# TensorE waits around the odd layer's index-score matmuls and the projection tiles interleaved with and following them

A Trainium2 kernel in raw Bass, reviewed for correctness before it was run.

## The reference

~~~python
import jax, jax.numpy as jnp
from jax import lax
import numpy as np
D_MODEL = 1024
BATCH = 1
SEQ = 1024
DEPTH = 2
DEC_BATCH = 1
DEC_SEQ = 32
PAST_LEN = 512
CHUNK = 64
Q_BLOCK = 128
D_HEAD = 64
H_A = (D_MODEL // 2) // D_HEAD
B_WIDTH = D_MODEL // 2
G_B = 4
B_CHUNK = 128
H_C = (D_MODEL // 2) // D_HEAD
KV_C = max(1, H_C // 4)
H_IDX = 4
D_IDX = 64
TOPK_MAX = 256
D_D = D_MODEL // 2
CONV_W = 3
D_FF = 4 * D_MODEL
N_EVEN = (DEPTH + 1) // 2
N_ODD = DEPTH // 2
EPS = 1e-6
NEG = -1e30
EVEN_SPLITS = (H_A * D_HEAD, H_A * D_HEAD, H_A * D_HEAD, B_WIDTH, B_WIDTH)
ODD_SPLITS = (H_C * D_HEAD, KV_C * D_HEAD, KV_C * D_HEAD, H_IDX * D_IDX, D_IDX, H_IDX, D_D, D_D, D_D)
EVEN_IN = sum(EVEN_SPLITS)
ODD_IN = sum(ODD_SPLITS)
MIX_OUT = H_A * D_HEAD + B_WIDTH
kernel_name = 'hybrid_streaming_encoder_step'
def rms_norm(x, g):
    xf = x.astype(jnp.float32)
    y = xf * lax.rsqrt(jnp.mean(xf * xf, axis=-1, keepdims=True) + EPS)
    return (y * g.astype(jnp.float32)).astype(x.dtype)
def split_cols(z, sizes):
    offs = np.cumsum((0,) + tuple(sizes))
    return [z[..., int(offs[i]):int(offs[i + 1])] for i in range(len(sizes))]
def to_blocks(a):
    b, s = a.shape[:2]
    return jnp.moveaxis(a.reshape((b, s // Q_BLOCK, Q_BLOCK) + a.shape[2:]), 1, 0)
def from_blocks(a):
    nb, b, qb = a.shape[:3]
    return jnp.moveaxis(a, 0, 1).reshape((b, nb * qb) + a.shape[3:])
def stick_breaking(q, k, v, q_pos, k_pos):
    f32 = jnp.float32
    z = jnp.einsum('bqhd,bkhd->bhqk', q.astype(f32), k.astype(f32)) * (D_HEAD ** -0.5)
    mask = k_pos[None, :] < q_pos[:, None]
    log_stay = jnp.where(mask, jax.nn.log_sigmoid(-z), 0.0)
    csum = jnp.cumsum(log_stay, axis=-1)
    after = csum[..., -1:] - csum
    w = jnp.where(mask, jnp.exp(jax.nn.log_sigmoid(z) + after), 0.0)
    return jnp.einsum('bhqk,bkhd->bqhd', w.astype(v.dtype), v)
def dsa_attend(q, qi, wi, q_pos, k, v, ki, k_pos, top_k):
    f32 = jnp.float32
    qk_idx = jnp.einsum('bqhe,bke->bqhk', qi.astype(f32), ki.astype(f32)) * (D_IDX ** -0.5)
    score = jnp.einsum('bqhk,bqh->bqk', jax.nn.relu(qk_idx), wi.astype(f32)) * (H_IDX ** -0.5)
    admissible = (k_pos[None, :] // CHUNK) <= (q_pos[:, None] // CHUNK)
    score = jnp.where(admissible, score, NEG)
    _, idx = lax.top_k(score, top_k)
    gather = jax.vmap(lambda rows, ii: rows[ii])
    k_sel = gather(k, idx)
    v_sel = gather(v, idx)
    sel_ok = (k_pos[idx] // CHUNK) <= (q_pos[None, :, None] // CHUNK)
    b_, nq = q.shape[:2]
    qg = q.reshape(b_, nq, KV_C, H_C // KV_C, D_HEAD)
    logits = jnp.einsum('bqgrd,bqkgd->bqgrk', qg.astype(f32), k_sel.astype(f32)) * (D_HEAD ** -0.5)
    logits = jnp.where(sel_ok[:, :, None, None, :], logits, NEG)
    p = jax.nn.softmax(logits, axis=-1)
    out = jnp.einsum('bqgrk,bqkgd->bqgrd', p.astype(v.dtype), v_sel)
    return out.reshape(b_, nq, H_C, D_HEAD)
def spatial_gate(u, vb, ws, bs, fresh_partial):
    pos = jnp.arange(B_CHUNK)
    causal = (pos[None, :] // CHUNK) <= (pos[:, None] // CHUNK)
    w = ws * causal.astype(ws.dtype)
    b_, t = vb.shape[:2]
    cg = B_WIDTH // G_B
    if fresh_partial:
        vr = vb.reshape(b_, 1, t, G_B, cg)
        w = w[:, :t, :t]
        bias = bs[:, :t]
    else:
        vr = vb.reshape(b_, t // B_CHUNK, B_CHUNK, G_B, cg)
        bias = bs
    mixed = jnp.einsum('gpq,bnqgc->bnpgc', w, vr) + bias.T[:, :, None]
    return u * mixed.reshape(b_, t, B_WIDTH)
def short_conv(cin, conv_w, prev):
    b_, t = cin.shape[:2]
    if prev is None:
        prev = jnp.zeros((b_, CONV_W - 1, D_D), cin.dtype)
    padded = jnp.concatenate([prev, cin], axis=1)
    y = conv_w[0] * padded[:, 0:t]
    for j in range(1, CONV_W):
        y = y + conv_w[j] * padded[:, j:j + t]
    return y, padded[:, t:]
def even_mixer(h, w_in, gq, gk, gb, ws, bs, w_out, past_k=None, past_v=None):
    b_, t = h.shape[:2]
    q, k, v, u, vb = split_cols(h @ w_in, EVEN_SPLITS)
    q = rms_norm(q.reshape(b_, t, H_A, D_HEAD), gq)
    k = rms_norm(k.reshape(b_, t, H_A, D_HEAD), gk)
    v = v.reshape(b_, t, H_A, D_HEAD)
    if past_k is None:
        pos = jnp.arange(t)
        att = from_blocks(lax.map(lambda a: stick_breaking(a[0], k, v, a[1], pos),
                                  (to_blocks(q), pos.reshape(-1, Q_BLOCK))))
    else:
        p = past_k.shape[1]
        att = stick_breaking(q, jnp.concatenate([past_k, k], axis=1),
                             jnp.concatenate([past_v, v], axis=1),
                             p + jnp.arange(t), jnp.arange(p + t))
    u = jax.nn.gelu(u)
    vb = rms_norm(jax.nn.gelu(vb), gb)
    gated = spatial_gate(u, vb, ws, bs, past_k is not None)
    out = jnp.concatenate([att.reshape(b_, t, -1), gated], axis=-1) @ w_out
    return out, k, v, vb
def odd_mixer(h, w_in, gq, gk, conv_w, w_out, past_k=None, past_v=None, past_ki=None, past_conv=None):
    b_, t = h.shape[:2]
    q, k, v, qi, ki, wi, gate_b, gate_c, hd = split_cols(h @ w_in, ODD_SPLITS)
    q = rms_norm(q.reshape(b_, t, H_C, D_HEAD), gq)
    k = rms_norm(k.reshape(b_, t, KV_C, D_HEAD), gk)
    v = v.reshape(b_, t, KV_C, D_HEAD)
    qi = qi.reshape(b_, t, H_IDX, D_IDX)
    if past_k is None:
        pos = jnp.arange(t)
        top_k = min(TOPK_MAX, t // 4)
        att = from_blocks(lax.map(lambda a: dsa_attend(a[0], a[1], a[2], a[3], k, v, ki, pos, top_k),
                                  (to_blocks(q), to_blocks(qi), to_blocks(wi), pos.reshape(-1, Q_BLOCK))))
    else:
        p = past_k.shape[1]
        top_k = min(TOPK_MAX, (p + t) // 4)
        att = dsa_attend(q, qi, wi, p + jnp.arange(t),
                         jnp.concatenate([past_k, k], axis=1),
                         jnp.concatenate([past_v, v], axis=1),
                         jnp.concatenate([past_ki, ki], axis=1),
                         jnp.arange(p + t), top_k)
    conv, new_conv = short_conv(gate_c * hd, conv_w, past_conv)
    out = jnp.concatenate([att.reshape(b_, t, -1), gate_b * conv], axis=-1) @ w_out
    return out, k, v, ki, new_conv
def sq_relu_ffn(h, w1, w2):
    return jnp.square(jax.nn.relu(h @ w1)) @ w2
def setup_inputs(seed: int = 0) -> dict:
    key = jax.random.key(seed)
    ks = iter(jax.random.split(key, 32))
    def nrm(shape, scale=1.0):
        return jax.random.normal(next(ks), shape, jnp.float32) * scale
    def gain(shape):
        return 1.0 + 0.05 * nrm(shape)
    return {
        'x_prompt': nrm((BATCH, SEQ, D_MODEL)),
        'x_sample': nrm((DEC_BATCH, DEC_SEQ, D_MODEL)),
        'cache_a_k': nrm((N_EVEN, DEC_BATCH, PAST_LEN, H_A, D_HEAD)),
        'cache_a_v': nrm((N_EVEN, DEC_BATCH, PAST_LEN, H_A, D_HEAD)),
        'cache_c_k': nrm((N_ODD, DEC_BATCH, PAST_LEN, KV_C, D_HEAD)),
        'cache_c_v': nrm((N_ODD, DEC_BATCH, PAST_LEN, KV_C, D_HEAD)),
        'cache_c_kidx': nrm((N_ODD, DEC_BATCH, PAST_LEN, D_IDX)),
        'state_d_conv': nrm((N_ODD, DEC_BATCH, CONV_W - 1, D_D)),
        'norm_mix_g': gain((DEPTH, D_MODEL)),
        'norm_ffn_g': gain((DEPTH, D_MODEL)),
        'w_in_even': nrm((N_EVEN, D_MODEL, EVEN_IN), D_MODEL ** -0.5),
        'gq_a': gain((N_EVEN, D_HEAD)),
        'gk_a': gain((N_EVEN, D_HEAD)),
        'g_b': gain((N_EVEN, B_WIDTH)),
        'ws_b': nrm((N_EVEN, G_B, B_CHUNK, B_CHUNK), B_CHUNK ** -0.5),
        'bs_b': gain((N_EVEN, G_B, B_CHUNK)),
        'w_out_even': nrm((N_EVEN, MIX_OUT, D_MODEL), MIX_OUT ** -0.5),
        'w_in_odd': nrm((N_ODD, D_MODEL, ODD_IN), D_MODEL ** -0.5),
        'gq_c': gain((N_ODD, D_HEAD)),
        'gk_c': gain((N_ODD, D_HEAD)),
        'conv_w_d': nrm((N_ODD, CONV_W, D_D), CONV_W ** -0.5),
        'w_out_odd': nrm((N_ODD, MIX_OUT, D_MODEL), MIX_OUT ** -0.5),
        'w_ffn1': nrm((DEPTH, D_MODEL, D_FF), D_MODEL ** -0.5),
        'w_ffn2': nrm((DEPTH, D_FF, D_MODEL), D_FF ** -0.5),
    }
def reference(x_prompt, x_sample, cache_a_k, cache_a_v, cache_c_k, cache_c_v, cache_c_kidx, state_d_conv,
              norm_mix_g, norm_ffn_g, w_in_even, gq_a, gk_a, g_b, ws_b, bs_b, w_out_even,
              w_in_odd, gq_c, gk_c, conv_w_d, w_out_odd, w_ffn1, w_ffn2):
    xp, xs = x_prompt, x_sample
    ak_p, av_p, ak_s, av_s, bv_s = [], [], [], [], []
    ck_p, cv_p, ci_p, ck_s, cv_s, ci_s, dc_p, dc_s = [], [], [], [], [], [], [], []
    for i in range(DEPTH):
        j = i // 2
        hp = rms_norm(xp, norm_mix_g[i])
        hs = rms_norm(xs, norm_mix_g[i])
        if i % 2 == 0:
            lw = (w_in_even[j], gq_a[j], gk_a[j], g_b[j], ws_b[j], bs_b[j], w_out_even[j])
            mp, kp, vp, _ = even_mixer(hp, *lw)
            ms, ks_, vs_, vbs = even_mixer(hs, *lw, past_k=cache_a_k[j], past_v=cache_a_v[j])
            ak_p.append(kp); av_p.append(vp)
            ak_s.append(ks_); av_s.append(vs_); bv_s.append(vbs)
        else:
            lw = (w_in_odd[j], gq_c[j], gk_c[j], conv_w_d[j], w_out_odd[j])
            mp, kp, vp, kip, cvp = odd_mixer(hp, *lw)
            ms, ks_, vs_, kis, cvs = odd_mixer(hs, *lw, past_k=cache_c_k[j], past_v=cache_c_v[j],
                                               past_ki=cache_c_kidx[j], past_conv=state_d_conv[j])
            ck_p.append(kp); cv_p.append(vp); ci_p.append(kip); dc_p.append(cvp)
            ck_s.append(ks_); cv_s.append(vs_); ci_s.append(kis); dc_s.append(cvs)
        xp = xp + mp
        xs = xs + ms
        xp = xp + sq_relu_ffn(rms_norm(xp, norm_ffn_g[i]), w_ffn1[i], w_ffn2[i])
        xs = xs + sq_relu_ffn(rms_norm(xs, norm_ffn_g[i]), w_ffn1[i], w_ffn2[i])
    return (xp, xs,
            jnp.stack(ak_p), jnp.stack(av_p), jnp.stack(ak_s), jnp.stack(av_s),
            jnp.stack(bv_s),
            jnp.stack(ck_p), jnp.stack(cv_p), jnp.stack(ci_p),
            jnp.stack(ck_s), jnp.stack(cv_s), jnp.stack(ci_s),
            jnp.stack(dc_p), jnp.stack(dc_s))
_drawn_inputs = setup_inputs
def setup_inputs(seed=0):
    import zlib
    import numpy as np
    out = dict(_drawn_inputs(seed))
    spreads = {}
    factors = {'gq_a': 4.208, 'gq_c': 8.0}
    for name, (base, spread) in spreads.items():
        noise = np.random.default_rng([zlib.crc32(name.encode()), seed]).standard_normal(out[name].shape)
        drawn = base * np.exp(spread * noise) if base else spread * noise
        out[name] = __import__('jax').numpy.asarray(drawn.astype(out[name].dtype))
    for name, factor in factors.items():
        out[name] = (out[name] * factor).astype(out[name].dtype)
    return out
~~~

## The kernel before

This version passed the check below.

Parts that the change does not touch are left out, as marked.

~~~python
from contextlib import ExitStack
import concourse.bass as bass
from concourse import mybir
F32 = mybir.dt.float32
F32R = mybir.dt.float32r
BF16 = mybir.dt.bfloat16
I32 = mybir.dt.int32
ALU = mybir.AluOpType
ACT = mybir.ActivationFunctionType
P = 128
D = 1024
KT = D // P
TP, TS = 1024, 32
NT = TP + TS
NTT = 9
NCH, CH = 3, NT // 3
FF = 4096
PAST = 512
PT = PAST // P
HD = 64
NH = 8
EPS = 1e-6
NEG = -1e30
SC_UP = 2.0 ** 24
BIG = 2.0 ** 100
QC = 512
UN = 2048
EQ, EK, EV, EU, EVB = 0, 4, 8, 12, 16
OQ, OK, OV, OKI, OB, OC, OH = 0, 4, 5, 8, 9, 13, 17
NZ = 21
ODD_UNITS = [(896, 196), (768, 128), (0, 256), (256, 256), (512, 256),
             (1604, 256), (1860, 256), (2116, 256), (2372, 256), (1092, 256), (1348, 256)]
U_EIN, U_EOUT, U_F0, U_OIN, U_OOUT, U_F1 = 0, 10, 14, 46, 57, 61
J_N0 = 0
J_EIN = 1
E_UNITS = [0, 2, 4, 7, 9, 11, 13, 16, 22, 25]
E_COLS = [2048, 2304, 1536, 1792, 0, 256, 512, 768, 1024, 1280]
E_SVB, E_SQ, E_RQ, E_SK, E_RK = 6, 15, 18, 24, 27
J_EOUT = J_EIN + 31
J_F0 = J_EOUT + 8
J_OI = J_F0 + 160
J_OIN = J_OI + 3
J_OS = J_OIN + 10
J_OR = J_OIN + 15
J_OOUT = J_OIN + 24
J_F1 = J_OOUT + 8
NCHUNK = FF // 256
TOPK = 256
TOPK_S = (PAST + TS) // 4
SCORE0 = [0, 0, 0] + [sum(P * (b + 1) for b in range(2, n)) for n in range(3, 9)]
SC_S = sum(P * (b + 1) for b in range(2, 8))
def tok(i):
    return i * P, (P if i < 8 else TS)
def build_encoder(nc, dram):
    ctx = ExitStack()
    with ctx:
# ... lines 57 to 59 left out
        def sem(name):
            return ctx.enter_context(nc.semaphore(name))
        ZB = NT * 4
# ... lines 63 to 67 left out
        Z = at("Z", o_z, [P, NZ, NT])
# ... lines 69 to 88 left out
        G_MIX, G_FFN, G_QA, G_KA, G_VB, G_QC, G_KC, G_CW = 0, 16, 32, 33, 34, 38, 39, 40
# ... lines 90 to 110 left out
        PS = ctx.enter_context(nc.psum_tensor("PS", [P, 8, 512], F32))
# ... lines 112 to 116 left out
        spill = nc.dram_tensor("x_spill", [P, KT * NT], F32).ap()
        w_stage = [sem("w_stage0"), sem("w_stage1")]
        w_hi_done = sem("w_hi_done")
        w_split = sem("w_split")
        job_done = sem("job_done")
        set_free = [sem("set_free0"), sem("set_free1")]
# ... lines 123 to 189 left out
        def gemm_in_unit(pe, u, j, widths=(P, P), du=0, dj2=0, blk=None, rhs=lambda k, b: h[:, k, b, :]):
            pe.wait_ge(w_split, u + 1 + du)
            for t, m in enumerate(widths):
                gemm_tile(pe, j + t, u % 2, KT, t * P, 256, m, rhs, dj2,
                          blk if t == 0 else None)
        def pe_ffn(pe, u0, j0, blkh, c0, times):
            pe.wait_ge(w_split, u0 + 1)
            gemm_tile(pe, j0, u0 % 2, KT, 0, 256, P, ffn_h, blk=blkh)
            pe.wait_ge(ss_add, 7 * times)
# ... lines 199 to 204 left out
            def chunk(c, first_up=True, du=0, dj2=0, dh=0):
                u, j = u0 + 2 * c + 1, j0 + 2 + 10 * c
                if first_up:
                    gemm_in_unit(pe, u, j, du=du, dj2=dj2, rhs=ffn_h)
                    u, j = u + 1, j + 2
                pe.wait_ge(w_split, u + 1 + du)
                pe.wait_ge(hid_ready, c0 + 2 * c + 2 + dh)
                for m in range(KT):
# ... lines 213 to 274 left out
        NBLK = [0, 2, 3, 5]
        GAIN = [G_MIX, G_FFN, G_MIX + 8, G_FFN + 8]
# ... lines 277 to 563 left out
        def pe_even_proj(pe):
            def unit(n, *between):
                pe.wait_ge(w_split, U_EIN + n + 1)
                for t in range(2):
                    gemm_tile(pe, J_EIN + E_UNITS[n] + t, n % 2, KT, t * P, 256, P, lambda k, b: h[:, k, b, :],
# ... lines 569 to 659 left out
        STEPS = [(0, [0, 1, 2, 3], 0, P), (1, [0, 1], 0, 2 * P), (1, [2, 3], 0, 2 * P)]
        STEPS += [(b_, [p_], 0, (b_ + 1) * P) for b_ in (2, 3) for p_ in range(4)]
        ONE = len(STEPS)
# ... lines 663 to 666 left out
        NS = len(STEPS)
        ORDER = [0, 1, 2, 3, 8, 4, 5, 6, 7]
# ... lines 669 to 676 left out
        def columns(s):
            b, ps, k0, w = STEPS[s]
            return w if b == 8 else len(ps) * w
        def kept_at(s):
            n = columns(s)
# ... lines 682 to 692 left out
        SCANS = [sum(2 * columns(x) // STEPS[x][3] for x in range(s + 1)) for s in range(NS)]
# ... lines 694 to 718 left out
        def pe_z(pe, s):
# ... lines 720 to 726 left out
            if newest(s):
                for e in range(2):
                    for n in range(len(ps)):
                        mm = pe.matmul(z[:, e, (n + 1) * w - P:(n + 1) * w], dneg_r[:, :], ident_r[:, :],
                                       start=False, stop=True, skip_group_check=True)
# ... lines 732 to 740 left out
                        pe.matmul(z[q, e, 0:TS], Z[r, EQ + p, TP:NT], Z[r, EK + p, TP:NT],
                                  start=True, stop=True, skip_group_check=True)
                    else:
                        mm = pe.matmul(z[q, e, :], Z[r, EQ + p, TP:NT], kpT[r, p, :],
                                       start=True, stop=True, skip_group_check=True)
            if own:
                for p in range(4):
                    for e in range(2):
                        mm = pe.matmul(z[TS * p:TS * p + TS, e, 0:TS], dneg[0:TS, 0:TS], ident[0:TS, 0:TS],
                                       start=False, stop=True, skip_group_check=True)
            mm.then_inc(a_z, 1)
        def pe_w_turns(pe, s, e):
            n = columns(s)
            pe.wait_ge(a_w, s + 1)
            if s >= 1:
                pe.wait_ge(a_pt[e], s)
            for c in range(0, n, P):
                m = min(P, n - c)
                mm = pe.transpose(PS[0:m, 4 + e, c:c + P], sg[s % 5][:, e, c:c + m], ident[:, :])
            mm.then_inc(a_tn[e], 1)
        def pe_w_v(pe, s):
            b, ps, k0, w = STEPS[s]
            pe.wait_ge(a_pt[0], s + 1)
            pe.wait_ge(a_pt[1], s + 1)
            q = ORDER.index(b)
            if q >= 2 and ps[0] == 0 and newest(s):
                pe.wait_ge(a_o, q - 1)
            for n, p in enumerate(ps):
                for kt in range(-(-w // P)):
                    for e in range(2):
                        h0 = (2 * p + e) * HD
                        x = wT[e][:, s % 2, :]
                        if b < 8:
                            x, v = x[:, n * w + kt * P:n * w + (kt + 1) * P], vtok[:, k0 // P + kt, h0:h0 + HD]
                        elif newest(s):
                            x, v = x[0:TS, p * TS:(p + 1) * TS], vtok[0:TS, 8, h0:h0 + HD]
                        else:
                            x, v = x[:, kt * P + p * TS:kt * P + (p + 1) * TS], vpt[:, kt, h0:h0 + HD]
                        m = P if b < 8 else TS
                        mm = pe.matmul(PS[64 * e:64 * e + 64, 6 + q % 2, p * m:(p + 1) * m], v, x,
                                       start=(newest(s) and kt == 0 and (b < 8 or p == 0)),
                                       stop=(k0 == 0 and (kt + 1) * P >= w), skip_group_check=True)
            mm.then_inc(a_pv, 1)
        def w_out(eng, s, e):
            m, n = (TS, P) if columns(s) < P else (P, columns(s))
            eng.wait_ge(a_tn[e], s + 1)
            if s >= 2:
                eng.wait_ge(a_pv, s - 1)
            return wT[e][0:m, s % 2, 0:n], PS[0:m, 4 + e, 0:n]
        def dve_stick(dve, ch):
            for x, y in ((ident_r, ident), (dneg_r, dneg)):
                dve.tensor_copy(x[:, :], y[:, :]).then_inc(a_c, 1)
            for k in range(2):
                for c in (QC, 2 * QC + 2):
                    ch.mark(dve.memset(kept[k][:, :, c:c + 1], 0.0))
            for t in (0, 2):
                dve.wait_ge(b_kt, t + 1)
                dve.tensor_copy(kpT[:, t, :], PS[:, 4 + t, :]).then_inc(b_kr[0], 1)
            ch.sync()
            for it in range(NS + 6):
                if 0 <= it - 3 < NS:
                    dst, src = w_out(dve, it - 3, 1)
                    dve.tensor_copy(dst, src).then_inc(a_pt[1], 1)
                s = it - 5
                if 0 <= s < NS and (s + 1 == NS or STEPS[s + 1][0] != STEPS[s][0]):
                    b = STEPS[s][0]
                    c0, m = tok(b)
                    dve.wait_ge(a_pv, s + 1)
                    dve.tensor_copy(Z[:, EQ:EQ + 4, c0:c0 + m],
                                    PS[:, 6 + ORDER.index(b) % 2, 0:4 * m].rearrange("p (k q) -> p k q", k=4))\
                       .then_inc(a_o, 1)
                if it < NS:
                    b, ps, k0, w = STEPS[it]
                    x, c0 = kept_at(it)
                    if kept_free(it):
                        dve.wait_ge(a_w, kept_free(it))
                    if not newest(it):
                        dve.wait_ge(a_sc, SCANS[it - 1])
                    for e in range(2):
                        dve.wait_ge(a_st, 2 * it + e + 1)
                        for c in range(0, columns(it), w):
                            at_e = x[:, e, c0 + c:c0 + c + w]
                            dve.tensor_tensor_scan(at_e[:, ::-1], zps(it)[:, e, c:c + w][:, ::-1],
                                                   ones[:, 0:1].to_broadcast([P, w]),
                                                   1.0 if newest(it) else x[:, e, c0 + w:c0 + w + 1],
                                                   ALU.mult, ALU.mult).then_inc(a_sc, 1)
        def act_stick(act):
            for t in (1, 3):
                act.wait_ge(b_kt, t + 1)
                act.activation(kpT[:, t, :], PS[:, 4 + t, :], ACT.Copy).then_inc(b_kr[1], 1)
            for it in range(NS + 3):
                if it < NS:
                    n = columns(it)
                    z = zps(it)[:, :, 0:n]
                    act.wait_ge(a_z, it + 1)
                    if it >= 5:
                        act.wait_ge(a_tn[1], it - 4)
                    act.activation(sg[it % 5][:, :, 0:n], z, ACT.Sigmoid).then_inc(a_sg, 1)
                    act.wait_ge(a_sg, it + 1)
                    for e in range(2):
                        act.activation(z[:, e, :], z[:, e, :], ACT.Sigmoid, scale=-1.0).then_inc(a_st, 1)
                if 0 <= it - 3 < NS:
                    dst, src = w_out(act, it - 3, 0)
                    act.activation(dst, src, ACT.Copy).then_inc(a_pt[0], 1)
        def pool_stick(pool):
            for s in range(NS):
                n = columns(s)
                x, c0 = kept_at(s)
                w = sg[s % 5][:, :, 0:n]
                pool.wait_ge(a_sc, SCANS[s])
                pool.tensor_tensor(w, w, x[:, :, c0 + 1:c0 + 1 + n], ALU.mult).then_inc(a_w, 1)
        r2 = lambda name, off, shape, dt=F32: at(name, o_h + off, shape, dt)
        Lb = r2("Lb", 0, [P, 6, D])
        vtc = r2("vtc", 24576, [P, NTT, P])
        ktc = r2("ktc", 29184, [P, NTT, P])
        kpTc = r2("kpTc", 33792, [P, 2, PAST])
        vptc = r2("vptc", 37888, [P, PT, P])
        m01 = r2("m01", 44032, [P, 2, 256])
        sel = Z[:, 6:9, 0:D]
        cinp = r2("cinp", 46080, [P, 4, NT + 4])
        st = r2("st", 63040, [P, 4, 72])
        yc = at("yc", o_z + OC * ZB, [P, NT + 2])
        ytap = at("ytap", o_z + (OC + 2) * ZB, [P, NT + 2])
        zslot = lambda name, s, shape: at(name, o_z + s * ZB, shape)
        qi = zslot("qi", 15, [P, 2, NT])
        kiD = zslot("kiD", 13, [P, NT])
        kipt = zslot("kipt", 14, [P, PT, P])
        kipT = at("kipT", o_z + 14 * ZB + 2112, [P, PAST])
        kitok = zslot("kitok", 17, [P, NTT, HD])
        reach = at("reach", o_z + 6 * ZB, [P, SC_S + PAST + TS], BF16)
        pT = [at(f"pT{i}", o, [P, D]) for i, o in enumerate((o_z + 6 * ZB, o_z + 6 * ZB + 4096,
                                                             o_z + OH * ZB, o_z + OH * ZB + 4096))]
        kS = Z[:, 8, :]
        kip_in, kid_in, kid_cp = sem("kip_in"), sem("kid_in"), sem("kid_cp")
        i_tp, i_rd = sem("i_tp"), sem("i_rd")
        ki_out, out_c = sem("ki_out"), sem("out_c")
        kptc = zslot("kptc", 7, [P, 2, PT, P])
        sel_done = sem("sel_done")
        spread5 = zslot("spread5", 9, [P, 5, P])
        O_SQ = [17, 18, 19, 20, 9]
        r_o = Z[:, 10, :]
        OT = [0, 1, 2, 3, 4, 5, 13, 14, 15, 16, 17, 18, 19, 20, 9, 10, 11, 12]
        OJ = [J_OIN + j for j in (0, 1, 2, 3, 4, 5, 6, 7, 8, 9, 11, 12, 13, 14, 20, 21, 22, 23)]
        cand_set, act_count = sem("cand_set"), sem("act_count")
        c_tp, c_rd = sem("c_tp"), [sem("c_rd_dve"), sem("c_rd_act")]
        ks_in, cp_in, vp_in, cst_in = sem("ks_in"), sem("cp_in"), sem("vp_in"), sem("cst_in")
        cv_done, y_done = sem("cv_done"), sem("y_done")
        cv_tp, cv_rd, out_s = sem("cv_tp"), sem("cv_rd"), sem("out_s")
        c_l, c_m, c_e, c_t, c_pv = (sem(x) for x in ("c_logits", "c_max", "c_exp", "c_turned", "c_pv"))
        c_pt = [sem("c_pt_act"), sem("c_pt_dve")]
        c_r, c_n, c_at = sem("c_recip"), sem("c_norm"), sem("c_at")
        NPAIR = 36
        BLOCKS = [0, 1, 2, 3, 8, 4, 5, 6, 7]
        ROWS = [P] * 6 + [TS]
        SC0 = [SCORE0[b] for b in range(2, 8)] + [SC_S]
        SCN = [P * (b + 1) for b in range(2, 8)] + [PAST + TS]
        ACT_BLOCKS, DVE_BLOCKS = (5, 4, 3), (2, 1, 6, 0)
        def banks(b, n, m):
            return PS[0:m, b:b + 2, :].rearrange("p b n -> p (b n)")[:, 0:n]
        def act_z_evac(act, j0, s0, n, func):
            Zf = Z[:, :, :].rearrange("p s n -> p (s n)")
            with act.Fori(0, n // 2) as i:
                for t in range(2):
                    act.wait_ge(job_done, j0 + t + 1 + i * 2)
                    dst = Zf[:, bass.ds(i * (2 * NT) + (s0 + t) * NT, NT)]
                    act.activation(tri3(dst), psz(j0 + t), func).then_inc(set_free[(j0 + t) % 2], 1)
        def pe_odd_sums(pe):
            pe.wait_ge(set_free[J_OS % 2], J_OS // 2)
            pe.wait_ge(n2_done, 3)
            for c in range(NCH):
                pe.matmul(psz(J_OS)[:, c, :], ones[0:1, :], Z[0:1, s_epsv, c * CH:(c + 1) * CH], start=True, stop=False)
            for t in range(5):
                pe.wait_ge(zsq, 13 + t)
                g = 32 * (t % 4)
                for c in range(NCH):
                    mm = pe.matmul(psz(J_OS)[g:g + 32, c, :], (heads5 if t == 4 else heads)[:, :],
                                   Z[:, O_SQ[t], c * CH:(c + 1) * CH], start=False, stop=(t > 0))
            mm.then_inc(job_done, 1)
        def pe_odd_spread(pe):
            pe.wait_ge(sp4, 2)
            pe.wait_ge(zr, 3)
            for t in range(5):
                j = J_OR + t
                pe.wait_ge(set_free[j % 2], j // 2)
                for c in range(NCH):
                    mm = pe.matmul(psz(j)[:, c, :], spread5[:, t, :], r_o[:, c * CH:(c + 1) * CH], start=True, stop=True)
                mm.then_inc(job_done, 1)
        UNITS = [(bi, t, c, min(512, SCN[bi] - c)) for bi in range(7) for t in range(2) for c in range(0, SCN[bi], 512)]
        GEMM_AT = [1, 4, 7, 10, 13, 16, 19, 21, 23]
        s_mm, s_relu, s_acc = sem("s_logits"), sem("s_relu"), sem("s_acc")
        oi_mm, oi_rd = sem("oi_chunk"), sem("oi_chunk_read")
        def s_banks(n, m, w):
            b0 = 2 * (n % 3)
            return PS[0:m, b0:b0 + 2, 0:w]
        def pe_scores(pe):
            pe.wait_ge(w_split, U_OIN + 3)
            for n, (bi, t, c, w) in enumerate(UNITS):
                if n >= 3:
                    pe.wait_ge(s_acc, 2 * n - 4)
                m = ROWS[bi]
                for e in range(2):
                    r = slice(64 * e, 64 * e + 64)
                    q = qi[r, t, (bi + 2) * P:(bi + 3) * P] if bi < 6 else qi[r, t, TP:NT]
                    if bi < 6:
                        keys = kiD[r, c:c + w]
                    else:
                        keys = kipT[r, :] if c == 0 else kiD[r, TP:NT]
                    mm = pe.matmul(s_banks(n, m, w)[:, e, :], q, keys, start=True, stop=True)
                mm.then_inc(s_mm, 1)
                if n in GEMM_AT:
                    pe_oi_part(pe, GEMM_AT.index(n))
        def pe_oi_part(pe, g):
            c, part = g // 3, g % 3
            if c == 2 and part == 0:
                pe.wait_ge(oi_rd, 1)
            terms = [(k, n, a, b) for k in range(KT) for n, (a, b) in enumerate(((0, 0), (0, 1), (1, 0)))]
            for k, n, a, b in terms[8 * part:8 * part + 8]:
                mm = pe.matmul(PS[:, 6 + c % 2, 0:CH], w_sp[:, U_OIN % 2, a, k * 256:k * 256 + P],
                               h[:, k, b, c * CH:(c + 1) * CH], start=(k == n == 0), stop=(k == KT - 1 and n == 2))
            if part == 2:
                mm.then_inc(oi_mm if c < 2 else job_done, 1)
        def pe_odd(pe):
            hh = lambda k, b: h[:, k, b, :]
            pe.wait_ge(w_split, U_OIN + 1)
            gemm_tile(pe, J_OI, U_OIN % 2, KT, P, 256, 68, hh, blk=3, ks=N2_KS)
            pe_n2_spread(pe)
            gemm_tile(pe, J_OI + 1, U_OIN % 2, KT, 0, 256, P, hh, between=lambda: pe_n2_tail(pe), at_k=2)
            evacuated(pe, J_OI)
            for i in range(NTT):
                c0, m = tok(i)
                mm = pe.transpose(PS[0:m, 7 - i // 7, (i % 7) * 68:(i % 7 + 1) * 68], Z[0:68, OKI, c0:c0 + m],
                                  ident[0:68, 0:68])
            mm.then_inc(i_tp, 1)
            def kip_turns():
                pe.wait_ge(kip_in, 32)
                pe.wait_ge(i_rd, 6)
                for i in range(PT):
                    mm = pe.transpose(PS[:, 6, i * P:(i + 1) * P], kipt[:, i, :], ident[:, :])
                mm.then_inc(i_tp, 1)
            pe.wait_ge(w_split, U_OIN + 2)
            gemm_tile(pe, J_OI + 2, (U_OIN + 1) % 2, KT, 0, 256, P, hh, between=kip_turns)
            evacuated(pe, J_OI + 1)
            evacuated(pe, J_OI + 2)
            pe.wait_ge(kid_in, 16)
            pe.wait_ge(kid_cp, 1)
            pe.wait_ge(i_rd, 7)
            pe_scores(pe)
            pe.wait_ge(s_acc, 2 * len(UNITS))
            gemm_tile(pe, J_OIN + 1, U_OIN % 2, KT, P, 256, P, hh)
            for s in range(1, 5):
                gemm_in_unit(pe, U_OIN + 2 + s, J_OIN + 2 * s)
            pe_odd_sums(pe)
            gemm_in_unit(pe, U_OIN + 7, J_OIN + 11)
            gemm_in_unit(pe, U_OIN + 8, J_OIN + 13)
            pe_odd_spread(pe)
            gemm_in_unit(pe, U_OIN + 9, J_OIN + 20)
            gemm_in_unit(pe, U_OIN + 10, J_OIN + 22)
            evacuated(pe, J_OOUT - 1)
            evacuated(pe, J_OOUT - 2)
            for n in range(6):
                s, b0 = (OV, 4) if n < 3 else (OK, -3)
                for t in range(3):
                    i = (n % 3) * 3 + t
                    c0, m = tok(i)
                    mm = pe.transpose(PS[0:m, b0 + n, t * P:(t + 1) * P], Z[:, s, c0:c0 + m], ident[:, :])
                if n == 2:
                    pe.wait_ge(cst_in, 16)
                    for j in range(2):
                        mm = pe.transpose(PS[:, 6, 3 * P + 4 * j:3 * P + 4 * j + 4], crow[0:4, j, :], ident[0:4, 0:4])
                mm.then_inc(c_tp, 1)
            pe.wait_ge(cp_in, 64)
            for n in range(2):
                for i in range(PT):
                    mm = pe.transpose(PS[:, 7 - 4 * n, i * P:(i + 1) * P], kptc[:, n, i, :], ident[:, :])
                mm.then_inc(c_tp, 1)
            pe.wait_ge(c_rd[0], 5)
            pe.wait_ge(c_rd[1], 6)
            pe.wait_ge(ks_in, 32)
            for it in range(NPAIR + 3):
                if it == 8:
                    pe.wait_ge(cv_done, 6)
                    for n, c in enumerate((NT + 2, TP)):
                        for j in range(2):
                            mm = pe.transpose(PS[0:4, 1, (2 * n + j) * P:(2 * n + j + 1) * P], cinp[:, :, c + j], ident[:, :])
                        mm.then_inc(cv_tp, 1)
                if it < NPAIR:
                    b, p = BLOCKS[it // 4], it % 4
                    g = p // 2
                    c0, m = tok(b)
                    if it >= 1:
                        pe.wait_ge(c_m, 2 * it)
                    if b < 8:
                        for c in range(0, (b + 1) * P, 512):
                            w = min(512, (b + 1) * P - c)
                            for e in range(2):
                                keys = Z[:, OK, :] if g == e else kS
                                r = slice(64 * e, 64 * e + 64)
                                mm = pe.matmul(PS[:, 2 * e + c // 512, 0:w], Z[r, OQ + p, c0:c0 + P], keys[r, c:c + w],
                                               start=True, stop=True)
                                if c + w == (b + 1) * P:
                                    mm.then_inc(c_l, 1)
                    else:
                        for e in range(2):
                            r = slice(64 * e, 64 * e + 64)
                            pe.matmul(PS[0:TS, 2 * e, :], Z[r, OQ + p, TP:NT], kpTc[r, 0 if g == e else 1, :],
                                      start=True, stop=True)
                        for e in range(2):
                            keys = Z[:, OK, :] if g == e else kS
                            r = slice(64 * e, 64 * e + 64)
                            pe.matmul(PS[0:TS, 2 * e + 1, 0:TS], Z[r, OQ + p, TP:NT], keys[r, TP:NT],
                                      start=True, stop=True).then_inc(c_l, 1)
                if 0 <= it - 2 < NPAIR:
                    pe_p_turns(pe, 2 * (it - 2))
                if 0 <= it - 3 < NPAIR:
                    pe_pv(pe, it - 3)
                if 0 <= it - 2 < NPAIR:
                    pe_p_turns(pe, 2 * (it - 2) + 1)
            pe.wait_ge(c_at, 9)
            pe_outproj(pe, U_OOUT, J_OOUT, 4)
        def pe_p_turns(pe, t):
            b, e = BLOCKS[t // 8], t % 2
            pe.wait_ge(c_n, t + 1)
            if t >= 1:
                pe.wait_ge(c_pt[1 - e], (t - 1) // 2 + 1)
            if b < 8:
                for kt in range(b + 1):
                    mm = pe.transpose(PS[:, 4 + kt // 4, (kt % 4) * P:(kt % 4 + 1) * P],
                                      Lb[:, t % 6, kt * P:(kt + 1) * P], ident[:, :])
            else:
                for kt in range(5):
                    w = P if kt < 4 else TS
                    mm = pe.transpose(PS[0:w, 4, kt * TS:(kt + 1) * TS],
                                      Lb[0:TS, t % 6, kt * P:kt * P + w], ident[0:TS, 0:TS])
            mm.then_inc(c_t, 1)
        def pe_pv(pe, i):
            q, b, p = i // 4, BLOCKS[i // 4], i % 4
            g = p // 2
            for e in range(2):
                pe.wait_ge(c_pt[e], i + 1)
            if p == 0 and q >= 2:
                pe.wait_ge(c_at, q - 1)
            if p == 0 and b == 8:
                pe.wait_ge(vp_in, 16)
            n, m = (b + 1, P) if b < 8 else (5, TS)
            for kt in range(n):
                for e in range(2):
                    w = pT[(2 * i + e) % 4]
                    if b < 8:
                        w, v = w[:, kt * P:(kt + 1) * P], vtc[:, kt, g * HD:(g + 1) * HD]
                    elif kt < 4:
                        w, v = w[:, kt * TS:(kt + 1) * TS], vptc[:, kt, g * HD:(g + 1) * HD]
                    else:
                        w, v = w[0:TS, kt * TS:(kt + 1) * TS], vtc[0:TS, 8, g * HD:(g + 1) * HD]
                    mm = pe.matmul(PS[64 * e:64 * e + 64, 6 + q % 2, p * P:p * P + m], v, w,
                                   start=(kt == 0), stop=(kt == n - 1))
            mm.then_inc(c_pv, 1)
        def act_odd(act, ch):
            evacuated(act, J_OI)
            act.activation(kiD[0:64, :], Z[0:64, OKI, :], ACT.Copy).then_inc(kid_cp, 1)
            def oi_chunk(c):
                dst = Z[:, OT[0], c * CH:(c + 1) * CH]
                if c < 2:
                    act.wait_ge(oi_mm, c + 1)
                    act.activation(dst, PS[:, 6 + c, 0:CH], ACT.Copy).then_inc(oi_rd, 1)
                else:
                    act.wait_ge(job_done, J_OIN + 1)
                    act.activation(dst, PS[:, 6, 0:CH], ACT.Copy).then_inc(set_free[J_OIN % 2], 1)
            for n, (bi, t, c, w) in enumerate(UNITS):
                act.wait_ge(s_mm, n + 1)
                x = s_banks(n, ROWS[bi], w)
                act.activation(x, x, ACT.Relu, scale=HD * HD ** -0.5).then_inc(s_relu, 1)
                if n in (8, 17):
                    oi_chunk(n // 9)
            oi_chunk(2)
            act.wait_ge(s_acc, 2 * len(UNITS))
            act.wait_ge(ki_out, 32)
            def count(n):
                act.wait_ge(cand_set, n + 1)
                for bi in ACT_BLOCKS:
                    r = slice(SC0[bi], SC0[bi] + SCN[bi])
                    act.activation(reach[:, r], score[:, r], ACT.Sign, scale=-1.0, bias=bs_[:, n % 2, bi:bi + 1],
                                   accum_out=bs_[:, 2, bi:bi + 1]).then_inc(act_count, 1)
            count(0)
            count(1)
            n = 2
            for t in range(10):
                for _ in range((0, 1, 3, 3, 3, 3, 2, 3, 3, 2)[t]):
                    count(n)
                    n += 1
                if t not in (0, 5):
                    j = OJ[t]
                    act.wait_ge(job_done, j + 1)
                    act.activation(tri3(Z[:, OT[t], :]), psz(j), ACT.Copy).then_inc(set_free[j % 2], 1)
                if t < 5:
                    evacuated(act, OJ[t])
                    act.activation(Z[:, O_SQ[t], :], Z[:, OQ + t, :], ACT.Square).then_inc(zsq, 1)
            for n in range(25, 28):
                count(n)
            act.wait_ge(job_done, J_OS + 1)
            act.activation(tri3(r_o), psz(J_OS), ACT.Sqrt).then_inc(set_free[J_OS % 2], 1)
            for n in range(28, 32):
                count(n)
            for n in range(3):
                i = n * 3
                act.wait_ge(c_tp, 4 + n)
                if n < 2:
                    act.activation(ktc[:, i:i + 3, :], PS[:, n, 0:3 * P].rearrange("p (i d) -> p i d", i=3), ACT.Copy).then_inc(c_rd[1], 1)
                else:
                    act.activation(ktc[:, 6:8, :], PS[:, n, 0:2 * P].rearrange("p (i d) -> p i d", i=2), ACT.Copy).then_inc(c_rd[1], 1)
                    act.activation(ktc[0:TS, 8, :], PS[0:TS, n, 2 * P:3 * P], ACT.Copy).then_inc(c_rd[1], 1)
            for n in range(2):
                act.wait_ge(c_tp, 7 + n)
                act.activation(kpTc[:, n, :], PS[:, 7 - 4 * n, :], ACT.Copy).then_inc(c_rd[1], 1)
            for it in range(NPAIR + 2):
                if it >= 2:
                    pt_out(act, 2 * (it - 2))
                if it < NPAIR:
                    b = BLOCKS[it // 4]
                    m, n = (P, (b + 1) * P) if b < 8 else (TS, PAST + TS)
                    for e in range(2):
                        t = 2 * it + e
                        x = Lb[0:m, t % 6, 0:n]
                        act.wait_ge(c_m, t + 1)
                        act.activation(x, x, ACT.Exp, scale=-1.0, bias=st[0:m, 0, t:t + 1],
                                       accum_out=st[0:m, 1, t:t + 1]).then_inc(c_e, 1)
            act_mix(act, 4, [0, 1, 2, 3, 9, 10, 11, 12], c_at, 9, out_c, 64)
        def pt_out(eng, t):
            b, e = BLOCKS[t // 8], t % 2
            x = pT[t % 4]
            eng.wait_ge(c_t, t + 1)
            if t >= 4:
                eng.wait_ge(c_pv, t // 2 - 1)
            pieces = ((x[:, 0:(b + 1) * P], banks(4, (b + 1) * P, P)),) if b < 8 else \
                     ((x[0:TS, P:P + TS], PS[0:TS, 4, P:P + TS]), (x[:, 0:P], PS[:, 4, 0:P]))
            for dst, src in pieces:
                ins = eng.activation(dst, src, ACT.Copy) if e == 0 else eng.tensor_copy(dst, src)
            ins.then_inc(c_pt[e], 1)
        def dve_odd(dve, ch):
            def out(j, dst, r, m=P):
                dve.wait_ge(job_done, j + 1)
                dve.tensor_tensor(tri3(dst), psz(j)[0:m], tri3(Z[0:m, r, :]), ALU.mult).then_inc(set_free[j % 2], 1)
            dve.wait_ge(n2_done, 3)
            out(J_OI, Z[0:68, OKI, :], s_r, 68)
# ... lines 1184 to 1193 left out
            dve.wait_ge(i_rd, 7)
            for n, (bi, t, c, w) in enumerate(UNITS):
                m = ROWS[bi]
                tile = bi + 2 if bi < 6 else 8
                s = score[0:m, SC0[bi] + c:SC0[bi] + c + w]
                dve.wait_ge(s_relu, n + 1)
                for e in range(2):
                    x, hh = s_banks(n, m, w)[:, e, :], 2 * t + e
                    v = wi[0:m, tile, hh:hh + 1]
                    if hh == 0:
                        dve.tensor_scalar(s, x, v, None, ALU.mult).then_inc(s_acc, 1)
                    else:
                        dve.wait_ge(s_acc, 2 * n + e)
                        dve.scalar_tensor_tensor(s, x, v, s, ALU.mult, ALU.add).then_inc(s_acc, 1)
                if t == 1 and c + w == SCN[bi] and bi < 6:
                    dve.wait_ge(s_acc, 2 * n + 2)
                    ch.link(dve.memset(score[0:64, SC0[bi] + SCN[bi] - 64:SC0[bi] + SCN[bi]], NEG))
            CNT, KV, KEPT, THR, UP, LOW = range(2, 8)
# ... lines 1212 to 1215 left out
            up_ = lambda r: state[:, r, 0:7].bitcast(I32)
            dve.wait_ge(s_acc, 2 * len(UNITS))
            dve.wait_ge(oi_rd, 2)
            ch.mark(dve.memset(f(CNT), 0.0))
# ... lines 1220 to 1291 left out
            LE = CNT
# ... lines 1293 to 1409 left out
        def sp_odd(sp_, weights):
            w = cols(dram["w_in_odd"][0])
            def unit(n):
                c, width = ODD_UNITS[n]
                weights(U_OIN + n, w[:, :, c:c + width], width)
            unit(0)
            unit(1)
# ... lines 1417 to 1465 left out
        CONSTS = 3
        @block.sync
        def _(sp_):
# ... lines 1469 to 1484 left out
            def weights(u, src, width=256, du=0):
                s = u % 2
                if u >= 2:
                    sp_.wait_ge(w_split, u - 1 + du)
                dst = stage_in[s][:, :, 0:width] if src.shape[1] == KT else stage_dn[s]
                sp_.dma_start(dst, src).then_inc(w_stage[s], 16)
# ... lines 1491 to 1535 left out
        def _(pool):
# ... lines 1537 to 1545 left out
            def last_job(u):
                if u < U_EOUT:
                    return J_EIN + E_UNITS[u] + 1
                for u0, j0, n in ((U_EOUT, J_EOUT, 4), (U_OOUT, J_OOUT, 4)):
                    if u0 <= u < u0 + n:
                        return j0 + 2 * (u - u0) + 1
                if U_OIN <= u < U_OOUT:
                    n = u - U_OIN
                    return J_OI + 2 * n + (1 if n in (0, 7, 8) else 6 if n > 8 else 0)
                u0, j0 = (U_F0, J_F0) if u < U_OIN else (U_F1, J_F1)
                n = u - u0
                if n == 0:
# ... lines 1558 to 1561 left out
            def split(u, du=0, ds=0, dj=0):
# ... lines 1563 to 1569 left out
                for q in range(0, UN, 512):
                    pool.wait_ge(w_hi_done, 4 * u + q // 512 + 1 + 4 * du)
                    lo = pool.tensor_tensor(w_sp[:, s, 1, q:q + 512], stage[:, s, q:q + 512],
                                            w_sp[:, s, 0, q:q + 512].bitcast(F32), ALU.subtract)
                lo.then_inc(w_split, 1)
            def split_ffn(u0):
                for n in range(3):
# ... lines 1577 to 1588 left out
            split_ffn(U_F0)
            split(U_OIN)
            pool.wait_ge(n2_sq, 7)
            split(U_OIN + 1)
            for u in range(U_OIN + 2, U_OOUT + 1):
                split(u)
            pool_odd(pool)
# ... lines 1596 to 1693 left out
_INS = ["x_prompt", "x_sample", "cache_a_k", "cache_a_v", "cache_c_k", "cache_c_v", "cache_c_kidx", "state_d_conv",
        "norm_mix_g", "norm_ffn_g", "w_in_even", "gq_a", "gk_a", "g_b", "ws_b", "bs_b", "w_out_even",
        "w_in_odd", "gq_c", "gk_c", "conv_w_d", "w_out_odd", "w_ffn1", "w_ffn2"]
_OUTS = [("y_prompt", (1, TP, D)), ("y_sample", (1, TS, D)),
# ... lines 1698 to 1705 left out
def kernel(**inputs):
# ... lines 1707 to 1712 left out
    for name in _INS:
        a = _np.ascontiguousarray(inputs[name])
        arrays[f"in_{name}"] = a
        dram[name] = nc.dram_tensor(f"in_{name}", a.shape, _mybir.dt.from_np(a.dtype), kind="ExternalInput").ap()
    for name, shape in _OUTS:
        dram[name] = nc.dram_tensor(f"out_{name}", shape, _mybir.dt.float32, kind="ExternalOutput").ap()
# ... lines 1719 to 1722 left out
~~~

## The change

The change shortens two TensorE stalls in the odd layer. The wait for the third input-projection weight unit moves from the head of `pe_scores` to the first `pe_oi_part`, the first place that reads those weights, so the first score units can start before the split is done. After the scores, the first projection tile waits for all but the last score unit, because that unit sits in banks the tile does not write.

~~~diff
--- before.py
+++ after.py
@@ -932,9 +932,8 @@
         def s_banks(n, m, w):
             b0 = 2 * (n % 3)
             return PS[0:m, b0:b0 + 2, 0:w]
         def pe_scores(pe):
-            pe.wait_ge(w_split, U_OIN + 3)
             for n, (bi, t, c, w) in enumerate(UNITS):
                 if n >= 3:
                     pe.wait_ge(s_acc, 2 * n - 4)
                 m = ROWS[bi]
@@ -949,8 +948,10 @@
                 mm.then_inc(s_mm, 1)
                 if n in GEMM_AT:
                     pe_oi_part(pe, GEMM_AT.index(n))
         def pe_oi_part(pe, g):
+            if g == 0:
+                pe.wait_ge(w_split, U_OIN + 3)
             c, part = g // 3, g % 3
             if c == 2 and part == 0:
                 pe.wait_ge(oi_rd, 1)
             terms = [(k, n, a, b) for k in range(KT) for n, (a, b) in enumerate(((0, 0), (0, 1), (1, 0)))]
@@ -984,9 +985,9 @@
             pe.wait_ge(kid_in, 16)
             pe.wait_ge(kid_cp, 1)
             pe.wait_ge(i_rd, 7)
             pe_scores(pe)
-            pe.wait_ge(s_acc, 2 * len(UNITS))
+            pe.wait_ge(s_acc, 2 * len(UNITS) - 2)
             gemm_tile(pe, J_OIN + 1, U_OIN % 2, KT, P, 256, P, hh)
             for s in range(1, 5):
                 gemm_in_unit(pe, U_OIN + 2 + s, J_OIN + 2 * s)
             pe_odd_sums(pe)
~~~

## The check

The check is the build for the chip, then a run in the instruction-level simulator with its race detector on. The run must end, and the outputs must be finite and agree with the reference within bounds. The ways it can end:

A. it passes
B. a data race: two accesses to the same memory (SBUF, PSUM or DRAM) that nothing orders, a PSUM bank conflict among them
C. a semaphore race: a wait that different increments can meet, or an increment or clear that is not ordered with a wait and can change what the wait sees
D. deadlock or hang: instructions wait on each other for ever, whether the build finds the cycle, the simulator stops, or the run times out
E. NaN or inf turns up in an output or on the way
F. wrong values: finite, but they differ from the reference by more than the check allows
G. a read of memory that was never written or still holds another tile's data, or an access out of bounds
H. the build refuses the kernel: no space, an operand or instruction that the hardware rules do not allow, or a check of the builder such as low-precision accumulation
I. the chip stops the program with an error

## The review, before the run

**Moved `w_split` wait.** `U_OIN` is 46, so unit 48 is split into `w_sp` set 0. Its first reader is `pe_oi_part(pe, 0)`, called after unit n=1. The wait `pe.wait_ge(w_split, U_OIN + 3)` now stands directly before those matmuls. Later parts and `gemm_tile(pe, J_OIN + 1, U_OIN % 2, ...)` follow in PE order.

Score units 0 and 1 now run ahead of that wait, but they read only `qi` and `kiD`. These are covered by `evacuated(pe, J_OI + 1)`, `evacuated(pe, J_OI + 2)`, `kid_in`, `kid_cp` and `i_rd >= 7`. Pool's split of unit 48 needs only earlier PE jobs (`last_job(U_OIN)` is `J_OI + 1`), so no cycle appears. The `score` buffer's location is not shown; an overlay that relied on the old wait is possible but unlikely.

**Ring of score banks.** The widths 384, 512, 640, 768, 896, 1024 and 544 give 1+1+2+2+2+2+2 = 12 chunks, and two `t` give 24 units. `s_acc` ends at 48. Inside the loop, `s_acc >= 2n-4` covers unit n-3, the previous user of the same two banks. This is unchanged.

**Shortened wait.** The new value is 46, so units 0 to 22 have been read. Unit 21 used banks 0-1, unit 22 banks 2-3 and unit 23 banks 4-5. `J_OI` is 200 and `J_OIN` is 203, so the first tile is job 204, set 0. Three chunks of 352 fp32 take three banks; two sets fill banks 0-5, presumably 0-2 and 3-5. Job 204 therefore touches banks 0-2, and 46 is exactly enough for it.

**The next job deserves the least trust.** `gemm_in_unit(pe, U_OIN + 3, J_OIN + 2)` issues job 205, set 1, which writes banks 3-5. DVE reads unit 23 from `PS[0:32, 4:6, 0:32]` and signals it only with `s_acc` 47 and 48. The old wait for 48 covered this job as well. What remains in front of job 205:
- `set_free[1] >= 102`, the usual `j // 2` count. The 102nd odd job is 203. ACT frees it in `oi_chunk(2)`, after its own Relu on unit 23 and `job_done >= 204`. ACT waits for `s_acc` 48 only on the line after `oi_chunk(2)`. This orders ACT's accesses to banks 4-5 before job 205, but not DVE's reads.
- `w_split >= U_OIN + 4`. Pool's split of unit 49 needs the staged weights and job `J_OI + 2`. No visible part of that chain passes through DVE's last accumulate.
- Job 204 itself. It delays job 205 by 72 matmuls in the three-term, eight-k, three-chunk scheme, but elapsed time is not an ordering edge.

Job 206 would be safe. Its `set_free[0] >= 103` comes from ACT's evacuation of 204, which follows `act.wait_ge(s_acc, 2 * len(UNITS))`. Job 205 comes before that and has no such edge.

TensorE's write of banks 4-5 and VectorE's read of unit 23 are therefore unordered on the same bytes. The Trainium skill's "PSUM — Partial Sum Buffer" says hardware does not arbitrate this and asks for a semaphore guard per bank and quadrant. In simulated time DVE probably finishes first, so values would likely be right; a detector based on ordering would still report it.

**Checked and safe.** Banks 6-7 for `pe_oi_part`: `i_rd >= 7` and `oi_rd >= 1` stand as before. `s_acc` has one incrementing engine, so 46 is unambiguous. ACT's later sign counts still wait for 48. Shapes, dtypes and arithmetic are unchanged. No count is raised, so a hang is not expected.

**Remaining doubt.** The bodies of `psz` and `gemm_tile`, and SP's order of weight loads, are not shown. A hidden DVE dependence in front of unit 49 could close the gap.

A 0.11, B 0.83, C 0.01, D 0.01, E 0.005, F 0.02, G 0.01, H 0.003, I 0.002.

Forecast: B.

## The result

The version failed with a data race.

~~~text
PsumBankConflict: PSUM bank conflict (core 0): PE WRITE(PS) and the earlier DVE READ(PS) both use PSUM bank 4, partitions 0-31, and nothing orders them: the earlier instruction is DVE instruction #589 and engine PE is only synchronized with DVE instructions through #588. Two engines may not access one 2048-byte PSUM bank within the same 32-partition quadrant at the same time, reads included and whether or not their bytes overlap (here partitions 0-31 on DVE and 0-127 on PE): the bank is one single-ported RAM per partition and the hardware does not arbitrate. On trn2 the NEFF runs to completion and NRT reports TRAINIUM_NC_ERROR_TYPE_PSUM_COLLISION (NRT_EXEC_COMPLETED_WITH_ERR, code 1004), a colliding read can return corrupted data and a colliding Activation or DVE write is mostly dropped; measured for every pairing of a PE write, an Activation read or write and a DVE read or write in one block, clean across quadrants and across banks. Order the two with a semaphore wait, or put them on different banks. (neuron-cc's scheduler fences such pairs, in a pass concourse does not run; Tile serializes the accesses to each PSUM bank.)
Prior Instruction I-3561 : DVE TensorScalarPtr wait:S[s_acc]>=46 out=[dt.float32@score_96_set+4736:[[4768, 32], [1, 32]]] in=[dt.float32@PS_set+2048:[[4096, 32], [1, 32]], dt.float32@wi_65_set+34:[[36, 32], [1, 1]], dt.float32@score_96_set+4736:[[4768, 32], [1, 32]]] op0=AluOpType.mult reverse0=False op1=AluOpType.add reverse1=False apply_transpose=False is_tensor_scalar_addr=False is_scalar_tensor_tensor=True is_tensor_tensor_scan=False negate_second_output=False  update:S[s_acc]++1
Current Instruction I-10190 :  PE Matmult out=[dt.float32@PS_set+2048:[[4096, 128], [1, 352]]] in=[dt.float32r@h_55_set+352:[[16896, 128], [1, 352]], dt.float32r@w_sp_57_set+4096:[[8192, 128], [1, 128]]] start_tensor_calc=True stop_tensor_calc=False tile_size=(128, 128) tile_position=(0, 0) 
~~~

## The repair

A later version passed the same check. Against the failing version:

~~~diff
--- before.py
+++ after.py
@@ -982,18 +982,19 @@
             gemm_tile(pe, J_OI + 2, (U_OIN + 1) % 2, KT, 0, 256, P, hh, between=kip_turns)
             evacuated(pe, J_OI + 1)
             evacuated(pe, J_OI + 2)
             pe.wait_ge(kid_in, 16)
             pe.wait_ge(kid_cp, 1)
             pe.wait_ge(i_rd, 7)
             pe_scores(pe)
             pe.wait_ge(s_acc, 2 * len(UNITS) - 2)
             gemm_tile(pe, J_OIN + 1, U_OIN % 2, KT, P, 256, P, hh)
+            pe.wait_ge(s_acc, 2 * len(UNITS))
             for s in range(1, 5):
                 gemm_in_unit(pe, U_OIN + 2 + s, J_OIN + 2 * s)
             pe_odd_sums(pe)
             gemm_in_unit(pe, U_OIN + 7, J_OIN + 11)
             gemm_in_unit(pe, U_OIN + 8, J_OIN + 13)
             pe_odd_spread(pe)
             gemm_in_unit(pe, U_OIN + 9, J_OIN + 20)
             gemm_in_unit(pe, U_OIN + 10, J_OIN + 22)
             evacuated(pe, J_OOUT - 1)
~~~

## Why

The fault is the shortened wait `pe.wait_ge(s_acc, 2 * len(UNITS) - 2)` placed before both the tile `J_OIN + 1` and the loop that follows it. It is enough for the first and too low for the second.

**Arithmetic.** There are 24 score units and each raises `s_acc` twice, so the final count is 48 and the new wait is for 46. Unit 23 uses banks `2 * (23 % 3)` = 4 and 5. Its two DVE reads raise `s_acc` to 47 and 48, so neither is covered.

**The DVE instruction in the message.** The prior instruction waits for `S[s_acc]>=46`, which is `2 * n + e` with n = 23 and e = 0. Its other operands agree:
- It reads PS at offset 2048 = 4 × 512, which is bank 4, over 32 rows and 32 columns.
- It updates `score` at 4736 = `SC_S` + 512 = 4224 + 512, the last chunk of the sample block.
- It reads `wi` at 34 = 8 × 4 + 2: tile 8, `hh` = 2.

**The PE instruction in the message.** It writes offset 2048 of PS, bank 4, for 352 columns. Its moving operand starts at `h` + 352, so this is column chunk 1 with k = 0. Its weights start at 4096 in `w_sp`, which is the second set at column 0, so an odd unit and t = 0. That fits unit `U_OIN + 3` = 49 and job `J_OIN + 2` = 205, the loop's first tile: set 1, banks 3 to 5.

**Why nothing orders them.** In code order PE waits for 46, runs job 204 and then starts job 205. Besides that wait, the edges into job 205 that the printed parts show or imply come from ACT, through `oi_chunk(2)`, and from Pool, through `w_split`. In `act_odd`, `oi_chunk(2)` stands before `act.wait_ge(s_acc, 2 * len(UNITS))`, so its release carries no knowledge of DVE's last reads. The tool confirms the gap: PE "is only synchronized with DVE instructions through #588" and the read is #589. That also closes the possibility of a hidden edge. The earlier wait for 48 stood in front of both jobs.

**The repair.** One line is added between `gemm_tile(pe, J_OIN + 1, ...)` and the loop: `pe.wait_ge(s_acc, 2 * len(UNITS))`. It makes PE wait for increments carried by both unit 23 reads, in banks 4 and 5, before job 205 may write. It also covers ACT's in-place Relu on those banks, because DVE waits for `s_relu` first. This is a real ordering edge and a cure, not a way to quiet the check.

The repaired version still holds the `- 2` wait before job 204, and it passes. So 46 is enough for job 204, which writes banks 0 to 2, last used by units 21 and 22. The moved `pe.wait_ge(w_split, U_OIN + 3)` in `pe_oi_part` also stays, so it had no part in the failure.

**Not settled.** The message reports missing order. It does not show that the two accesses overlapped in time or that any value was wrong. The matmuls of job 205 may in practice start long after DVE has finished.

## On a chip

It could do harm: the Trainium skill's "PSUM — Partial Sum Buffer" says that a TensorE write and a VectorE read on one bank and quadrant are not arbitrated, that the run ends with status 1004, and that a colliding read mostly returns wrong data, which here would spoil index scores of the sample block. A collision needs the accesses to overlap in time, or nearly so, and the matmuls of job 204 stand between the wait and job 205, so it may be rare; no chip run is shown.

## The review in hindsight

The forecast and the place were both right. The deciding step was to follow the shortened wait past the tile it was written for: "46 is exactly enough for it", and then that job 205 "writes banks 3-5" while unit 23 is still read from banks 4 and 5.

The second useful step was to read `act_odd` in order. It saw that "ACT waits for `s_acc` 48 only on the line after `oi_chunk(2)`", so the `set_free` release could not stand in for the removed edge. It also refused to count the duration of job 204 as ordering.

The tool names that pair: the first DVE read of unit 23 in bank 4 against a PE write there. The doubt left open, a hidden DVE dependence before unit 49, was closed by the message. Its statement that job 206 is safe fits the code but is not tested by any run shown. No real flaw stands out.

## What to carry to other kernels

When a wait is lowered because the next instruction does not touch the last buffer, list the banks of every later instruction that the old wait also covered, up to the next edge that covers the last reader. A release from a third engine counts only if that engine was ordered behind the reader, directly or through others, before the release, so read its program order line by line. Intervening work is not an ordering edge. In the passing version the lower wait stays before the early tile and the full wait stands before the first tile that reuses the late banks.
